# A change to a kernel

A Trainium2 kernel in raw Bass. Each change is traced through the code before it is run; then its result is given, and at the end why.

## The inputs

From the reference program:

~~~python
D_MODEL = 2048
BATCH = 1
SEQ = 256
DEPTH = 1
GRID_W = 64
CTX_LEN = 256
EPS = 1e-6
N_MOD = 6
D_MIX = D_MODEL
D_FOURIER = D_MIX // 2
N_FOURIER_GROUPS = 4
FOURIER_GROUP = D_FOURIER // N_FOURIER_GROUPS
D_SSM = D_MIX - D_FOURIER
SSM_HEAD_DIM = 64
SSM_HEADS = D_SSM // SSM_HEAD_DIM
SSM_GROUPS = 2
SSM_STATE = 128
SSM_CONV = 3
SSM_CHUNK = 128
D_BC = SSM_GROUPS * SSM_STATE
D_XBC = D_SSM + 2 * D_BC
OFF_Z = D_FOURIER
OFF_XBC = OFF_Z + D_SSM
OFF_DT = OFF_XBC + D_XBC
D_IN_PROJ = OFF_DT + 2 * SSM_HEADS
PEER_HEADS = 8
PEER_TOPK = 16
PEER_N_KEYS = 128
PEER_EXPERTS = PEER_N_KEYS * PEER_N_KEYS
PEER_KEY_DIM = 128
PEER_HALF = PEER_KEY_DIM // 2
PEER_TOKEN_BLOCK = 128
kernel_name = 'fourier_ssd_peer_hybrid_dit'
~~~

The reference program's inputs, by name, type and shape:

~~~text
x: float32 [1, 256, 2048]
c: float32 [1, 2048]
ctx: float32 [1, 256, 2048]
c_ctx: float32 [2048]
w_mod: float32 [1, 2048, 12288]
b_mod: float32 [1, 12288]
g_pre_mix: float32 [1, 2048]
g_post_mix: float32 [1, 2048]
g_pre_ffn: float32 [1, 2048]
g_post_ffn: float32 [1, 2048]
w_in: float32 [1, 2048, 3616]
w_fmix: float32 [1, 4, 256, 256]
conv_w: float32 [1, 3, 1536]
conv_b: float32 [1, 1536]
dt_bias_f: float32 [1, 16]
dt_bias_b: float32 [1, 16]
a_log_f: float32 [1, 16]
a_log_b: float32 [1, 16]
d_skip_f: float32 [1, 16]
d_skip_b: float32 [1, 16]
ssm_norm_w: float32 [1, 1024]
w_out: float32 [1, 2048, 2048]
w_query: float32 [1, 2048, 1024]
sub_keys_1: float32 [1, 8, 128, 64]
sub_keys_2: float32 [1, 8, 128, 64]
expert_u: float32 [1, 16384, 2048]
expert_v: float32 [1, 16384, 2048]
~~~

## The kernel

This version passes the check below. Parts that the changes do not touch are left out, as marked.

~~~python
from contextlib import ExitStack
import concourse.bass as bass
from concourse import mybir
F32 = mybir.dt.float32
U32 = mybir.dt.uint32
ALU = mybir.AluOpType
ACT = mybir.ActivationFunctionType
AX = mybir.AxisListType
P = 128
D = 2048
KT = D // P
NQ = 512
EPS = 1e-6
HEADS, HD = 16, 64
OFF_XBC, OFF_DT = 2048, 3584
XBLK, BBLK, NBLK = 8, 10, 12
GROUPS = 4
PH = 8
TOPK = 16
NKEYS = 128
UNITS = 2 * PH
# ... lines 22 to 26 left out
MASKED = -1e30
LOWEST = -3.0e38
C_C, C_CTX, C_BMOD, C_GPM, C_GQM, C_GPF, C_GQF, C_CW, C_CB, C_NW = 0, 16, 32, 128, 144, 160, 176, 192, 228, 240
NCOL = 248
K_ID, K_ONE, K_TU, K_TL, K_MF, K_MB = range(6)
NCST = 6
KIB = 256
RING = ([("scale", n) for n in range(4)]
        + [("in", OFF_XBC + n * NQ) for n in range(3)]
        + [("in", n * NQ) for n in range(4)]
        + [("out", n * NQ) for n in range(4)]
        + [("query", n * NQ) for n in range(2)])
R_XBC, R_FZ, R_OUT, R_QUERY = 4, 7, 11, 15
AHEAD = 4
SHIFTS = 8
SHIFT_AFTER = [3, 2, 3]
# ... lines 43 to 51 stand in the diff
          cols_in, rows_in, cst_in, dft_in, iota_in, out):
    with ExitStack() as ctx:
        arena = ctx.enter_context(nc.sbuf_tensor("arena", [P, 207 * KIB], F32))
        PS = ctx.enter_context(nc.psum_tensor("PS", [P, 8, NQ], F32))
        def sem(name):
            return ctx.enter_context(nc.semaphore(name))
        def at(kib, words):
            assert int(kib * KIB) + words <= 207 * KIB
            return arena[:, int(kib * KIB):int(kib * KIB) + words]
# ... lines 61 to 65 left out
        dt_raw, dt_abs, dt, adt, cum, wst, ecum, dec = [at(72 + 0.5 * i, 128) for i in range(8)]
# ... lines 67 to 71 left out
        AT = at(84, 1024).rearrange("p (b n) -> p b n", b=2)
        catF = at(88, 2048).rearrange("p (k t) -> p k t", k=8)
# ... lines 74 to 80 stand in the diff
        xs = at(136, 4096).rearrange("p (t c) -> p t c", t=4)
        brow = at(152, 1024).rearrange("p (t g n) -> p t g n", t=4, g=2)
        BT = at(156, 1024).rearrange("p (g t) -> p g t", g=2)
# ... lines 84 to 89 left out
        Grow = [at(96, D), at(104, D), at(170, D), at(162, D)]
# ... lines 91 to 99 left out
        cst = at(184, NCST * P).rearrange("p (m n) -> p m n", m=NCST)
        misc = at(187.5, 896)
        temp = at(191, 16 * KIB)
        modrow = [temp[:, 512 * i:512 * i + 512] for i in range(2)]
        s2pad = temp[:, 1032:1544].rearrange("p (k c) -> p k c", c=32)
        convin = [temp[:, 516 * i:516 * i + 516].rearrange("p (s t) -> p s t", s=2) for i in range(2)]
        convmid = [temp[:, 1032 + 512 * i:1544 + 512 * i].rearrange("p (s t) -> p s t", s=2) for i in range(2)]
        convout = [temp[:, 2056 + 512 * i:2568 + 512 * i].rearrange("p (s t) -> p s t", s=2) for i in range(2)]
# ... lines 108 to 114 stand in the diff
        cand, cand_cut = ex[:, 640:896], ex[:, 896:1152]
        used = [0]
        def small(n, space=misc, dtype=F32):
            a = used[0]
            used[0] += n
            assert used[0] <= 896
            return space.bitcast(dtype)[:, a:a + n] if dtype != F32 else space[:, a:a + n]
        cols = small(NCOL)
        s2 = small(2 * KT).rearrange("p (k c) -> p k c", c=2)
# ... lines 124 to 131 stand in the diff
        xsq, fsq, fss = small(2), small(8), small(2)
        warm = small(1)
        nmax = small(2)
        esum = small(2)
        beta = small(2 * AHEAD).rearrange("p (b s) -> p b s", s=2)
        fixed = small(48)
# ... lines 138 to 152 left out
        ident, ones = cst[:, K_ID, :], cst[:, K_ONE, :]
        def dth(v):
            return v.rearrange("p (d t h) -> p d t h", d=2, t=4)
# ... lines 156 to 159 left out
        small_in = sem("small_in")
        row_in = [sem(f"row_in{t}") for t in range(4)]
        mid_in, late_in = sem("mid_in"), sem("late_in")
        keys_in = sem("keys_in")
        ring_in = [sem(f"ring_in{s}") for s in range(2)]
        piece_in = [sem(f"piece_in{i}") for i in range(2)]
        tail_in = [sem(f"tail_in{s}") for s in range(MORE_TAILS)]
        act_order, dve_order, pool_order = sem("act_order"), sem("dve_order"), sem("pool_order")
        s2_ready, ssq_ready, var_ready, std_ready = sem("s2_ready"), sem("ssq_ready"), sem("var_ready"), sem("std_ready")
        xn_ready, xt_ps, ht_evac = sem("xn_ready"), sem("xt_ps"), sem("ht_evac")
        mod_ps, modrow_evac, modT_ps, ht_mod = sem("mod_ps"), sem("modrow_evac"), sem("modT_ps"), sem("ht_mod")
        pads, s2pad_ready = sem("pads"), sem("s2pad_ready")
        shift_in = [sem(f"shift_in{s}") for s in range(3)]
        shf_ready, betapart_ready = sem("shf_ready"), sem("betapart_ready")
        shift_ps, ht_shift, beta_ps, beta_ready = sem("shift_ps"), sem("ht_shift"), sem("beta_ps"), sem("beta_ready")
        xbc_ps, convin_evac, convmid_ready, cv_ready = sem("xbc_ps"), sem("convin_evac"), sem("convmid_ready"), sem("cv_ready")
        tr_ps, row_evac = sem("tr_ps"), sem("row_evac")
        tail_used, col_ps = sem("tail_used"), sem("col_ps")
# ... lines 178 to 190 stand in the diff
            "h2T_ps", "h2T_evac", "q_ps", "q_evac", "keys_zero", "sc_ps", "sc_evac")]
        u_in = [sem(f"u_in{s}") for s in range(NU)]
        v_in = [sem(f"v_in{s}") for s in range(NU)]
        early_in = [sem(f"early_in{s}") for s in range(EARLY)]
        nmax_ready, eexp_ready, idx_ready, gate_ready = sem("nmax_ready"), sem("eexp_ready"), sem("idx_ready"), sem("gate_ready")
        u_used, v_used, coef_ready, pool_go = sem("u_used"), sem("v_used"), sem("coef_ready"), sem("pool_go")
        gelu_ready, esum_ready, coef_done, route_copy, route_step, dve_go = [sem(n) for n in (
            "gelu_ready", "esum_ready", "coef_done", "route_copy", "route_step", "dve_go")]
        tailc_ready, dtpart_ready = sem("tailc_ready"), sem("dtpart_ready")
        acc_ps, fsq_ready, out_ready, out_done = [sem(n) for n in (
            "acc_ps", "fsq_ready", "out_ready", "out_done")]
        block = ctx.enter_context(nc.Block())
        def chain(eng, order):
            count = [0]
            def step(ins):
                count[0] += 1
                ins.then_inc(order, 1)
                eng.wait_ge(order, count[0])
# ... lines 209 to 229 left out
        def _(sp):
            wide = {"in": w_in, "out": w_out, "query": w_query}
            def ring_load(j):
                i = j - 2
                if i >= R_OUT:
                    sp.wait_ge(wo_ps, 2 * (i - R_OUT + 1))
                elif i >= R_FZ:
                    sp.wait_ge(h_ps, 2 * (i - R_FZ + 1))
                elif i == R_XBC:
                    sp.wait_ge(beta_ps, 1)
                elif i > R_XBC:
                    sp.wait_ge(xbc_ps, 4 * (i - R_XBC + 1))
                elif j == R_XBC + 1:
                    sp.wait_ge(shift_ps, SHIFTS)
                elif i >= 0:
                    sp.wait_ge(mod_ps, i + 1)
                name, c0 = RING[j]
                if name == "scale":
                    src = w_mod[4 * P * c0:4 * P * (c0 + 1), D:2 * D].rearrange("(k p) n -> p k n", p=P)
                    for i in range(PIECES):
                        sp.dma_start(wmod_slot[j % 2][:, i:i + 1], src[:, i:i + 1]).then_inc(ring_in[j % 2], 16)
                    return
                src = wide[name].rearrange("(k p) n -> p k n", p=P)[:, :, c0:c0 + NQ]
                for i in range(PIECES):
                    part = slice(i * KT // PIECES, (i + 1) * KT // PIECES)
                    sp.dma_start(wring[j % 2][:, part], src[:, part]).then_inc(piece_in[min(i, 1)] if j == R_XBC else ring_in[j % 2], 16)
            for dst, src in ((cols, cols_in), (cst[:, 0:K_TU], cst_in[:, 0:K_TU]), (rowv, rows_in.to_broadcast([P, 128])), (fixed, iota_in)):
                sp.dma_start(dst, src).then_inc(small_in, 16)
            ring_load(0)
            for t in range(2):
                sp.dma_start(xrow[t], x[t * P:(t + 1) * P, :]).then_inc(row_in[t], 16)
            ring_load(1)
            for t in range(2):
                sp.dma_start(ctxrow[t], ctx_in[t * P:(t + 1) * P, :]).then_inc(row_in[2 + t], 16)
            for j in range(2, R_XBC + 1):
                ring_load(j)
            for i in range(SHIFTS):
                if i >= 3:
                    sp.wait_ge(shift_ps, i - 2)
                elif i:
                    sp.wait_ge(mod_ps, 4)
                else:
                    sp.wait_ge(xt_ps, 16)
                src = w_mod[2 * P * i:2 * P * (i + 1), 0:D].rearrange("(k p) n -> p k n", p=P)
                sp.dma_start(shift_slot[i % 3], src).then_inc(shift_in[i % 3], 16)
            ring_load(R_XBC + 1)
            sp.wait_ge(xn_ready, 2)
            sp.dma_start(dtw, w_in.rearrange("(k p) n -> p k n", p=P)[:, :, OFF_DT:OFF_DT + 32]).then_inc(mid_in, 16)
            sp.dma_start(cst[:, K_TU:], cst_in[:, K_TU:]).then_inc(mid_in, 16)
            for j in range(R_XBC + 2, R_FZ + 1):
# ... lines 280 to 298 stand in the diff
                sp.wait_ge(out_ready, i + 1)
                sp.dma_start(out[t * P:(t + 1) * P, part], xrow[t][:, part]).then_inc(out_done, 16)
            sp.wait_ge(out_done, 2 * PARTS * 16)
        @block.gpsimd
        def _(pool):
# ... lines 304 to 308 left out
            def tail_load(s, half, k, slots=tail_slot):
                src = w_mod[bass.ds(k * P, P), bass.ds(half * 1024 + 4096, 1024)]
                nc.gpsimd.dma_start(slots[s], src).then_inc(tail_in[s], 16)
            pool.wait_ge(shift_ps, SHIFTS)
            for k in range(KT):
                if k >= MORE_TAILS:
                    pool.wait_ge(tail_used, k - MORE_TAILS + 1)
                tail_load(k % MORE_TAILS, 0, k)
            with pool.Fori(1, 4) as half:
                for k in range(KT):
                    pool.wait_ge(tail_used, half * KT + (k - MORE_TAILS + 1))
# ... lines 320 to 353 left out
            for k in range(KT):
                if k >= TAILS:
                    pool.wait_ge(tail_used, 4 * KT + k - TAILS + 1)
                tail_load(k % TAILS, 4, k, tail_late)
            pool.wait_ge(yg_ready, 2)
            pool.wait_ge(y_ps, 2)
            with pool.Fori(5, 8) as half:
                for k in range(KT):
                    pool.wait_ge(tail_used, half * KT + (k - TAILS + 1))
                    pool.sem_inc(pool_go, 1)
                    tail_load(k % TAILS, half, k)
            pool.wait_ge(col_ps, 5)
# ... lines 366 to 370 left out
            pool.wait_ge(col_ps, 8)
            for n in range(2 * TOPK):
                if n % TOPK == 0:
                    pool.wait_ge(idx_ready, n // TOPK + 1)
                if n == EARLY - 1:
                    pool.wait_ge(h2_ready, 2)
# ... lines 377 to 383 stand in the diff
                    if first and u == 0 and j == NU - EARLY:
                        eng.wait_ge(u_used, 2 * TOPK)
# ... lines 386 to 402 left out
        def _(act):
            step = chain(act, act_order)
            A = nc.scalar.activation
            act.wait_ge(small_in, 16 * N_SMALL)
            A(s2[:, :, 0], cols[:, C_C:C_C + KT], ACT.Silu).then_inc(s2_ready, 1)
# ... lines 408 to 454 left out
            def rows_out(b):
                act.wait_ge(tr_ps, b + 1)
                src = PS[:, 2 + b % 2, :].rearrange("p (t c) -> p t c", t=4)
                dst = xs[:, :, b * P:(b + 1) * P] if b < XBLK else brow[:, :, b - XBLK, :]
                A(dst, src, ACT.Copy).then_inc(row_evac, 1)
            for b in range(NBLK + 2):
# ... lines 461 to 466 left out
                if b == DT_AT + 1:
                    act.wait_ge(dt_ps, 1)
                    A(dtpart, PS[:, 7, :], ACT.Copy).then_inc(dtpart_ready, 1)
                    act.wait_ge(dtabs_ready, 1)
                    step(A(dt_abs, dt_abs, ACT.Exp))
                    step(A(rowv[:, 32:64], rowv[:, 32:64], ACT.Exp))
                    A(dt_abs, dt_abs, ACT.Ln, bias=1.0).then_inc(ln_ready, 1)
                if b == DT_AT + 3:
                    act.wait_ge(cum_ps, 1)
                    A(cum, PS[:, 6, 0:128], ACT.Copy).then_inc(cum_ready, 1)
                    act.wait_ge(cum_ready, 1)
                    A(ecum, cum, ACT.Exp).then_inc(dec_ready, 1)
# ... lines 479 to 484 stand in the diff
                    act.wait_ge(tail_used, 4 * KT)
                act.wait_ge(h_ps, j + 1)
                dst = (frow if j < 4 else zrow)[t][:, c * NQ:(c + 1) * NQ]
                A(dst, PS[:, j % 2, :], ACT.Copy if j < 4 else ACT.Silu).then_inc(h_evac, 1)
# ... lines 489 to 494 stand in the diff
            fz_out(0)
            act.wait_ge(st_ps, 1)
            A(SFA.rearrange("p (a b) -> p a b", a=2), PS[:, 6:8, :], ACT.Copy).then_inc(st_used, 1)
# ... lines 498 to 500 left out
            act.wait_ge(st_ps, 3)
            A(SBA.rearrange("p (a b) -> p a b", a=2), PS[:, 6:8, :], ACT.Copy).then_inc(st_used, 1)
# ... lines 503 to 508 stand in the diff
            fz_out(7)
            def pq_out(g):
# ... lines 511 to 513 left out
                A(PQ, PS[:, 0:2, :], ACT.Copy).then_inc(pq_evac, 1)
            def at_out(g):
                act.wait_ge(at_ps, g + 1)
                A(AT, PS[:, 2:4, :], ACT.Copy).then_inc(at_evac, 1)
            def yf_out(g):
                act.wait_ge(yf_ps, g + 1)
                A(catF[:, 2 * g:2 * g + 2, :], PS[:, 4, :].rearrange("p (b t) -> p b t", b=2), ACT.Copy).then_inc(yf_evac, 1)
            def y_squares(c):
                act.wait_ge(yg_ready, c + 1)
                for g in range(2):
                    A(zrow[c][:, g * NQ:(g + 1) * NQ], yssm[c][:, g * NQ:(g + 1) * NQ], ACT.Square,
                      accum_out=gsq[:, 2 * c + g:2 * c + g + 1]).then_inc(gsq_ready, 1)
# ... lines 526 to 534 left out
            def wo_out(n, t):
                act.wait_ge(wo_ps, 2 * n + t + 1)
                ps = PS[:, (n % 2) * 2 + t, :]
# ... lines 538 to 546 stand in the diff
            def x1_norm(t):
                act.wait_ge(x1_ready, t + 1)
# ... lines 549 to 551 left out
            act.wait_ge(yt_ps, 2)
            act.wait_ge(tail_used, 5 * KT)
# ... lines 554 to 561 stand in the diff
            y_norm(1)
            def h2T_out(t):
                for q in range(4):
                    act.wait_ge(h2T_ps, 4 * t + q + 1)
                    A(h2T[t][:, 4 * q:4 * q + 4, :], PS[:, q, :].rearrange("p (k t) -> p k t", k=4),
                      ACT.Copy).then_inc(h2T_evac, 1)
            def scores_out(u):
                act.wait_ge(sc_ps, u + 1)
                if u % PH == 0:
                    act.wait_ge(h2_ready, 2) if u else act.wait_ge(x1_ready, 2)
                A(scores[:, u, :], PS[:, 6 + u % 2, 0:256], ACT.Copy).then_inc(sc_evac, 1)
# ... lines 573 to 576 left out
            for u in range(UNITS):
                t, h = divmod(u, PH)
                act.wait_ge(q_ps, u + 1)
                A(qT[:, h, t * P:(t + 1) * P], PS[:, 4 + u % 2, 0:P], ACT.Copy).then_inc(q_evac, 1)
                if u != 1:
                    scores_out(max(u - 1, 0))
                if u == 0:
# ... lines 584 to 593 stand in the diff
                    if g == 0:
                        eng.wait_ge(gate_ready, u + 1)
                    A(gelu[:, p, GR * g:GR * g + GR], dots[:, p, GR * g:GR * g + GR], ACT.Gelu).then_inc(gelu_ready, 1)
                    eng.wait_ge(gelu_ready, u * (TOPK // GR) + g + 1)
                    for j in range(GR * g, GR * g + GR):
                        A(coef[:, p, j:j + 1], gelu[:, p, j:j + 1], ACT.Copy, scale=gate[:, p, j:j + 1]).then_inc(coef_done, 1)
                    eng.wait_ge(coef_done, u * TOPK + GR * (g + 1))
                    for j in range(GR * g, GR * g + GR):
                        if not (type(u) is int and u * TOPK + j < 8):
                            eng.wait_ge(v_used, u * TOPK + (j - 7))
                        A(diag_slot[j % 8], ident, ACT.Copy, scale=coef[:, p, j:j + 1]).then_inc(coef_ready, 1)
                    if g == 1 and not (type(u) is int and u in (0, UNITS - 1)):
                        softmax_exp(u + 1, 1 - p)
            def after_block(eng, blk):
                if blk:
                    A(warm, ones[:, 0:1], ACT.Sqrt)
                for b in range(4):
                    eng.wait_ge(acc_ps, 3 * blk + b + 1) if b < 3 else eng.wait_ge(v_used, (blk + 1) * PH * TOPK)
# ... lines 612 to 617 left out
        def _(dve):
            step = chain(dve, dve_order)
            V = nc.vector
            tt, stt, ts = V.tensor_tensor, V.scalar_tensor_tensor, V.tensor_scalar
            step(V.memset(s2pad, 0.0))
            dve.wait_ge(s2_ready, 2)
            V.tensor_copy(s2pad[:, :, 0:2], s2).then_inc(s2pad_ready, 1)
            dve.wait_ge(ssq_ready, 4)
            ts(rstd, ssq, 1.0 / D, EPS, ALU.mult, ALU.add).then_inc(var_ready, 1)
            dve.wait_ge(std_ready, 1)
            step(V.reciprocal(rstd, rstd))
            for t in range(4):
                if t >= 2:
                    dve.wait_ge(xt_ps, 4 * (t - 1))
                ts(xn[t % 2], (xrow + ctxrow)[t], rstd[:, t:t + 1], None, ALU.mult).then_inc(xn_ready, 1)
# ... lines 633 to 643 left out
            for k in range(KT):
                for s in range(2):
                    ts(hT[:, s, k, :], hT[:, s, k, :], scl[:, s, k:k + 1], None, ALU.mult).then_inc(ht_mod, 1)
# ... lines 647 to 651 left out
            def tail_tiles(n0, n1):
                for n in range(n0, n1):
                    half, k = divmod(n, KT)
                    slot = n % (MORE_TAILS if half < 4 else TAILS)
                    times = n // MORE_TAILS + 1 if half < 4 else 4 * KT // MORE_TAILS + (n - 4 * KT) // TAILS + 1
                    dve.wait_ge(tail_in[slot], 16 * times)
                    acc, tile = tail_acc[half], (tail_late if half == 4 else tail_slot)[slot]
                    if k == 0:
                        if half in (2, 3, 7):
                            dve.wait_ge(col_ps, {2: 1, 3: 2, 7: 6}[half])
                        if half == 4:
                            dve.wait_ge(st_ps, 6)
                        ins = ts(acc, tile, s2[:, k, 0:1], None, ALU.mult)
                    else:
                        ins = stt(acc, tile, s2[:, k, 0:1], acc, ALU.mult, ALU.add)
                    ins.then_inc(tail_used, 1)
                    dve.wait_ge(tail_used, n + 1)
            def conv(b):
# ... lines 670 to 673 left out
                src, mid = convin[b % 2], convmid[b % 2][:, 0:ns, :]
# ... lines 675 to 680 left out
            for k in range(KT):
                for s in range(2):
                    ts(hT[:, s, k, :], hT[:, s, k, :], shf[:, s, k:k + 1], None, ALU.add).then_inc(ht_shift, 1)
                if k == KT // 2 - 1:
                    dve.wait_ge(beta_ps, 2)
                    V.tensor_copy(beta, PS[:, 6, 0:P].rearrange("p (b s) -> p b s", b=AHEAD)[:, :, 0:2]).then_inc(beta_ready, 1)
            for b in range(NBLK):
                conv(b)
                if b == DT_AT + 1:
# ... lines 690 to 694 left out
                    stt(dt_abs, dt_raw, -1.0, dt_raw, ALU.mult, ALU.min).then_inc(dtabs_ready, 1)
                    dve.wait_ge(ln_ready, 1)
                    step(stt(dt, dt_raw, 0.0, dt_abs, ALU.max, ALU.add))
                    for d in range(2):
                        ea = rowv[:, 32 + 16 * d:48 + 16 * d].unsqueeze(1).to_broadcast([P, 4, HEADS])
                        stt(dth(adt)[:, d], dth(dt)[:, d], -1.0, ea, ALU.mult, ALU.mult).then_inc(adt_ready, 1)
                if b == DT_AT + 3:
                    dve.wait_ge(cum_ready, 1)
                    tt(wst, PS[:, 6, 128:256], cum, ALU.subtract).then_inc(dif_ready, 1)
                    dve.wait_ge(dec_ready, 3)
                    tt(wst, wst, dt, ALU.mult).then_inc(wst_ready, 1)
# ... lines 706 to 722 stand in the diff
                dve.wait_ge(e_ready, i + 1)
                dve.wait_ge(gt_evac, 1)
                e4 = E[d].rearrange("p (g h l) -> p g h l", g=2, h=8)
                for g in range(2):
                    gt = GT[:, g, c, :].unsqueeze(1).to_broadcast([P, 8, P])
                    tt(e4[:, g], e4[:, g], gt, ALU.mult).then_inc(m_ready, 1)
            def st_update(n, new, old):
# ... lines 730 to 733 left out
                tt(n2, n2, PS[:, 6:8, :], ALU.add).then_inc(st_used, 1)
                dve.wait_ge(st_used, n + 1)
            def y_add(c):
                dve.wait_ge(y_ps, c + 1)
                dve.wait_ge(y_init, c + 1)
                y2 = yssm[c].rearrange("p (a b) -> p a b", a=2)
                tt(y2, y2, PS[:, 6:8, :], ALU.add).then_inc(y_used, 1)
                dve.wait_ge(y_used, c + 1)
            def o_add(i):
                c, d = divmod(i, 2)
                dve.wait_ge(o_ps, i + 1)
                tt(heads(R[:, 0:1024]), PS[:, 6:8, :].rearrange("p b (h c) -> p (b h) c", c=HD),
                   per_head(ecum, d, c), ALU.mult).then_inc(o_used, 1)
# ... lines 747 to 750 left out
            def y_gate(c):
                dve.wait_ge(h_evac, 8)
                tt(yssm[c], yssm[c], zrow[c], ALU.mult).then_inc(yg_ready, 1)
                if c:
                    tail_tiles(64, 80)
                dve.wait_ge(gsq_ready, 2 * c + 2)
                rs = grs[:, 2 * c:2 * c + 2]
                ts(rs, gsq[:, 2 * c:2 * c + 2], 1.0 / NQ, EPS, ALU.mult, ALU.add).then_inc(gvar_ready, 1)
                dve.wait_ge(gstd_ready, c + 1)
                step(V.reciprocal(rs, rs))
                for g in range(2):
# ... lines 762 to 774 stand in the diff
            d_make(1)
# ... lines 776 to 785 stand in the diff
            d_make(3)
            m_make(3)
# ... lines 788 to 794 left out
            def yt_out(c):
                dve.wait_ge(yt_ps, c + 1)
                nw = cols[:, C_NW:C_NW + 8].unsqueeze(2).to_broadcast([P, 8, P])
                src = PS[:, 2 + 4 * c:4 + 4 * c, :].rearrange("p b (k t) -> p (b k) t", t=P)
# ... lines 799 to 823 stand in the diff
                dve.wait_ge(wo_evac, 7 + t)
                r = yss[:, t:t + 1]
# ... lines 826 to 832 stand in the diff
            def x1_variance(t):
                dve.wait_ge(xsq_ready, t + 1)
                ts(xsq[:, t:t + 1], xsq[:, t:t + 1], 1.0 / D, EPS, ALU.mult, ALU.add).then_inc(xvar_ready, 1)
            def h2_make(t):
# ... lines 837 to 846 stand in the diff
            def top16(vals, inds, src, cut, go):
                go(V.max(vals[:, 0:8], src))
                go(V.max_index(inds[:, 0:8], vals[:, 0:8], src))
                go(V.match_replace(cut, vals[:, 0:8], src, LOWEST))
                go(V.max(vals[:, 8:16], cut))
                go(V.max_index(inds[:, 8:16], vals[:, 8:16], cut))
# ... lines 853 to 860 left out
            def pick_keys(eng, u, p):
                eng.wait_ge(sc_evac, u + 1 if type(u) is int and u <= 1 else UNITS)
# ... lines 863 to 866 left out
                V.tensor_copy(s_cur.unsqueeze(1), scores[:, u:u + 1, :] if type(u) is int else scores[:, bass.ds(u, 1), :]).then_inc(route_copy, 1)
# ... lines 868 to 920 left out
            def after_block(eng, blk):
                f = fss[:, blk:blk + 1]
                eng.wait_ge(fsq_ready, 4 * (blk + 1))
                step(V.tensor_reduce(f, fsq[:, 4 * blk:4 * blk + 4], AX.X, ALU.add))
# ... lines 925 to 931 stand in the diff
                    tt(xrow[blk][:, part], xrow[blk][:, part], h2row[blk][:, part], ALU.add).then_inc(out_ready, 1)
            pick_keys(dve, 0, 0)
# ... lines 934 to 938 left out
        def _(pe):
            M = nc.tensor.matmul
# ... lines 941 to 1012 left out
            def back_transposes(b):
                pe.wait_ge(cv_ready, b + 1)
                pe.wait_ge(row_evac, b - 1) if b >= 2 else pe.wait_ge(convin_evac, b + 3)
                src = convout[b % 2].rearrange("p s t -> p (s t)") if b < XBLK else BT[:, b - XBLK, :]
# ... lines 1017 to 1026 left out
            for b in range(NBLK + 2):
# ... lines 1028 to 1039 left out
                if b == DT_AT:
                    pe.wait_ge(mid_in, 32)
                    for i in range(4):
                        for j in range(4):
                            k = 4 * i + j
                            ins = M(PS[32 * j:32 * j + 32, 7, :].rearrange("p (s t) -> p s t", s=2), dtw[:, k, :], hT[:, :, k, :],
                                    start=(i == 0), stop=(i == 3), tile_position=(0, 32 * j))
                    ins.then_inc(dt_ps, 1)
                if b == DT_AT + 1:
                    pe.wait_ge(dtpart_ready, 1)
# ... lines 1050 to 1055 stand in the diff
                    M(PS[:, 6, 64:128], cst[:, K_TL, :], adt[:, 64:128], start=True, stop=True)
                    M(PS[:, 6, 128:256], ones, adt, start=True, stop=True).then_inc(cum_ps, 1)
                if b in (7, 9, 11):
                    column_sums((b - 7) // 2)
            def half_chunk(j):
                c, t = divmod(j, 2)
                ring_wait(R_FZ + c)
                pe.wait_ge(h_evac, j - 1) if j >= 2 else pe.wait_ge(convin_evac, NBLK)
                for k in range(KT):
# ... lines 1065 to 1077 stand in the diff
                pe.wait_ge(st_used, n) if n else pe.wait_ge(gt_evac, 1)
                if n == 0:
# ... lines 1080 to 1086 left out
            def y_inside(c):
                pe.wait_ge(w_ready, 6 if c == 0 else 10)
                pe.wait_ge(m_ready, 4 * c + 4)
# ... lines 1090 to 1094 left out
                ins.then_inc(y_ps, 1)
            def y_state(i):
# ... lines 1097 to 1103 left out
                ins.then_inc(o_ps, 1)
            def pq(g):
# ... lines 1106 to 1110 left out
                for b in range(2):
                    for m, k in ((0, 0), (0, 1), (2, 0), (2, 1)):
                        ins = M(PS[:, b, 256 * (m // 2):256 * (m // 2) + 256], dft[:, k, m, b * P:(b + 1) * P],
# ... lines 1114 to 1120 stand in the diff
                        ins = M(PS[:, 2 + b, :].rearrange("p (m n) -> p m n", m=2), frow[k][:, ch:ch + P], dft[:, k, 0:2, :],
                                start=(k == 0), stop=(k == 1))
                ins.then_inc(at_ps, 1)
            def yf_make(g):
                pe.wait_ge(at_evac, g + 1)
# ... lines 1126 to 1128 left out
                for b in range(2):
                    for n, (m, k) in enumerate(((0, 0), (0, 1), (1, 0), (1, 1))):
                        ins = M(PS[:, 4, 256 * b:256 * b + 256], PQ[:, k, 256 * m + P * b:256 * m + P * b + P],
                                AT[:, k, 256 * m:256 * m + 256], start=(n == 0), stop=(n == 3))
                ins.then_inc(yf_ps, 1)
            def y_transposes(c):
                pe.wait_ge(yn_ready, 2 * c + 2)
                pe.wait_ge(at_evac, 4) if c == 0 else pe.wait_ge(y_used, 2)
                for k in range(8):
# ... lines 1138 to 1157 stand in the diff
            half_chunk(3)
            state(3)
# ... lines 1160 to 1169 stand in the diff
            y_state(0)
            at_make(0)
# ... lines 1172 to 1181 left out
            yf_make(2)
            pq(3)
# ... lines 1184 to 1200 stand in the diff
                    ins = M(PS[:, (n % 2) * 2 + t, :], cat[:, k % 8, t * P:(t + 1) * P], wring[(R_OUT + n) % 2][:, k, :],
                            start=(k == 0), stop=(k == KT - 1))
                return ins
            pe.wait_ge(yf_evac, GROUPS)
            for n in range(4):
                ring_wait(R_OUT + n)
# ... lines 1207 to 1212 left out
                for t in range(2):
                    if n >= 2:
# ... lines 1215 to 1225 stand in the diff
                for q in range(4):
                    if t:
                        pe.wait_ge(h2T_evac, q + 1)
                    for i in range(4):
                        k = 4 * q + i
                        ins = nc.tensor.transpose(PS[:, q, i * P:(i + 1) * P], h2row[t][:, k * P:(k + 1) * P], ident)
                    ins.then_inc(h2T_ps, 1)
            def query(u):
# ... lines 1234 to 1241 stand in the diff
                    if h == 0 and k % 4 == 0:
                        pe.wait_ge(h2T_evac, 4 * t + k // 4 + 1)
                    ins = M(PS[:, 4 + u % 2, 0:P], wring[j % 2][:, k, (h % 4) * P:(h % 4 + 1) * P], h2T[t][:, k, :],
                            start=(k == 0), stop=(k == KT - 1))
                ins.then_inc(q_ps, 1)
            def key_scores(u):
                t, h = divmod(u, PH)
# ... lines 1249 to 1254 stand in the diff
            for u in range(UNITS):
                query(u)
                if u == 0:
                    pe.wait_ge(keys_in, 32)
                if u != 1:
# ... lines 1260 to 1273 stand in the diff
                                stop=(type(u) is int and u % PH == PH - 1 and j == TOPK - 1))
                        if type(u) is int and u % PH == PH - 1 and j == TOPK - 1 and b < 3:
# ... lines 1276 to 1281 left out
def _layout(i):
# ... lines 1283 to 1286 left out
    cst = np.stack([np.eye(P), np.ones((P, P)), upper, upper.T, np.where(upper, 0, MASKED),
# ... lines 1288 to 1293 left out
    cols = np.concatenate([_columns(i["c"]), _columns(i["c_ctx"]), _columns(i["b_mod"]), _columns(i["g_pre_mix"]),
# ... lines 1295 to 1317 left out
~~~

## The check

Each version is built for the chip and then run in the instruction-level simulator with its race detector on. The run must end, and the outputs must be finite and agree with the reference within bounds. A version can fail by a data race, a semaphore race, a deadlock, NaN or inf, wrong values, a read of memory that it has not written, or a refusal by the build. The simulator fills memory that was never written with NaN and refuses most reads of bytes that still belong to an earlier tile. The race detector takes semaphore waits and drains, with what follows from them, as order. Queue order serves between TensorE's matmuls and transposes, except in the row-tile case below; on another engine it does not order a compute instruction's write after an earlier compute instruction's read, whatever the distance. It also counts as data races, when nothing orders them, two engines on one PSUM bank and 32-partition quadrant, reads included; two matmuls from different row tiles of one tiling mode into one bank and quadrant; and two Pool instructions in which different Q7 cores both read or both write the same 16 partitions, the cores being counted from each operand's start partition. A wait on an engine's compute instruction covers its earlier compute instructions. Most reads of SBUF or PSUM bytes last written under another tensor's name are refused, padding included.

## Change 1, to the kernel above

~~~diff
--- before.py
+++ after.py
@@ -43,9 +43,10 @@
 PIECES = 4
 DT_AT = AHEAD + 1
 TAIL_QUOTA = [2, 3, 5, 7, 7, 7, 7, 6, 6, 6, 5, 3]
-SPREAD_AT = [(0, 0), (0, 1), (1, 1)]
+ROWS_AT = (1, 1)
 SUMS_AT = {(1, 0): [4, 5], (2, 0): [6], (3, 0): [7]}
 H2T_AT = 4
+LAST_ROWS_AT = 6
 EXP_AT = [2, 10]
 STATES = [(2, 0), (3, 0), (3, 1), (2, 1), (0, 0), (1, 1)]
 def build(nc, x, ctx_in, w_mod, w_in, w_fmix, w_out, w_query, k1t, k2t, expert_u, expert_v,
@@ -74,7 +75,7 @@
         tail_slot = [at(k + 4 * s, 1024) for k in (112, 162) for s in range(TAILS)]
         tail_late = [at(136 + 4 * s, 1024) for s in range(TAILS)]
         tail_acc = [at(k, 1024) for k in (128, 132, 128, 132, 152, 132, 128, 132)]
-        R = at(112, 2048)
+        R = at(112, 1024)
         E = [at(120 + 8 * d, 2048) for d in range(2)]
         ctxrow = [at(136 + 8 * t, D) for t in range(2)]
         xn = [at(162 + 8 * t, D) for t in range(2)]
@@ -108,7 +109,9 @@
         wx = [temp[:, 0:1024], temp[:, 1024:2048]]
         yssm = [temp[:, 2048:3072], at(156, 1024)]
         GT = temp[:, 3080:3592].rearrange("p (g c l) -> p g c l", g=2, c=2)
-        diag_all = temp[:, 0:2048].rearrange("p (k n) -> p k n", k=KT)
+        rowsT, cumT = temp[:, 3840:3968], temp[:, 3968:4096]
+        rows_dram = nc.dram_tensor("tail_rows", (64, P), F32, kind="Internal").ap()
+        cum_dram = nc.dram_tensor("cum_rows", (P, P), F32, kind="Internal").ap()
         ex = at(199, 7 * KIB)
         s_cur, s_cut = ex[:, 0:256], ex[:, 256:384]
         onehot = ex[:, 384:640].rearrange("p (a b) -> p a b", a=TOPK)
@@ -124,8 +127,8 @@
         modc = small(64).rearrange("p (n c) -> p n c", c=2)
         scl = small(2 * KT).rearrange("p (s k) -> p s k", s=2)
         shf = small(2 * KT).rearrange("p (s k) -> p s k", s=2)
-        tailc = small(64).rearrange("p (v k) -> p v k", v=4)
-        rowv = small(128)
+        tails = small(64 + 128)
+        tailc, rowv = tails[:, 0:64].rearrange("p (v k) -> p v k", v=4), tails[:, 64:192]
         ssq, rstd = small(4), small(4)
         gsq, grs = small(4), small(4)
         ysq, yss = small(8), small(2)
@@ -178,13 +181,16 @@
         dt_ps, dtabs_ready, ln_ready, adt_ready, cum_ps = sem("dt_ps"), sem("dtabs_ready"), sem("ln_ready"), sem("adt_ready"), sem("cum_ps")
         cum_ready, dif_ready, dec_ready, wst_ready = sem("cum_ready"), sem("dif_ready"), sem("dec_ready"), sem("wst_ready")
         h_ps, h_evac, gt_ps, gt_evac = sem("h_ps"), sem("h_evac"), sem("gt_ps"), sem("gt_evac")
-        r_ready, b_ps, d_ready, e_ready, m_ready = sem("r_ready"), sem("b_ps"), sem("d_ready"), sem("e_ready"), sem("m_ready")
+        decay_in = [sem(f"decay_in{d}") for d in range(2)]
+        d_ready, e_ready, m_ready = sem("d_ready"), sem("e_ready"), sem("m_ready")
         w_ready, st_ps, st_used, y_ps, y_used, y_init = sem("w_ready"), sem("st_ps"), sem("st_used"), sem("y_ps"), sem("y_used"), sem("y_init")
         o_ps, o_used = sem("o_ps"), sem("o_used")
         pq_ps, pq_evac, at_ps, at_evac, yf_ps, yf_evac = sem("pq_ps"), sem("pq_evac"), sem("at_ps"), sem("at_evac"), sem("yf_ps"), sem("yf_evac")
         yg_ready, gsq_ready, gvar_ready, gstd_ready, yn_ready, yt_ps, yt_evac = [sem(n) for n in (
             "yg_ready", "gsq_ready", "gvar_ready", "gstd_ready", "yn_ready", "yt_ps", "yt_evac")]
-        wo_ps, wo_evac, diag_ready, g_ps, g_evac = sem("wo_ps"), sem("wo_evac"), sem("diag_ready"), sem("g_ps"), sem("g_evac")
+        wo_ps, wo_evac = sem("wo_ps"), sem("wo_evac")
+        vec_ready, rows_ps, rows_evac = sem("vec_ready"), sem("rows_ps"), sem("rows_evac")
+        dram_out, grow_in = sem("dram_out"), sem("grow_in")
         yvar_ready, ystd_ready, x1_ready, xsq_ready, xvar_ready, xstd_ready, h2_ready = [sem(n) for n in (
             "yvar_ready", "ystd_ready", "x1_ready", "xsq_ready", "xvar_ready", "xstd_ready", "h2_ready")]
         h2T_ps, h2T_evac, q_ps, q_evac, keys_zero, sc_ps, sc_evac = [sem(n) for n in (
@@ -280,19 +286,54 @@
                 ring_load(j)
             sp.dma_start(fmix, w_fmix.rearrange("g (b p) n -> p g b n", p=P)).then_inc(late_in, 16)
             sp.dma_start(dft, dft_in).then_inc(late_in, 16)
-            for j in range(R_FZ + 1, R_OUT + 2):
+            def decay_load(i):
+                c, d = divmod(i, 2)
+                r0 = 64 * d + HEADS * c
+                src = cum_dram[r0:r0 + HEADS, :].rearrange("h l -> (h l)").unsqueeze(0).to_broadcast([P, HEADS * P])
+                sp.dma_start(E[d], src).then_inc(decay_in[d], 16)
+            def rows_store(stage, r0, r1):
+                sp.wait_ge(rows_evac, stage)
+                sp.dma_start(rows_dram[r0:r1, :], rowsT[r0:r1, :]).then_inc(dram_out, 16)
+                sp.wait_ge(dram_out, 16 * stage + 16)
+            def grow_load(v):
+                src = rows_dram[KT * v:KT * v + KT, :].rearrange("k p -> (k p)").unsqueeze(0).to_broadcast([P, D])
+                sp.dma_start(Grow[v], src).then_inc(grow_in, 16)
+            sp.wait_ge(cum_ready, 2)
+            sp.dma_start(cum_dram, cumT).then_inc(dram_out, 16)
+            ring_load(R_FZ + 1)
+            sp.wait_ge(dram_out, 16)
+            sp.wait_ge(tail_used, 4 * KT)
+            decay_load(0)
+            sp.wait_ge(col_ps, 4)
+            decay_load(1)
+            ring_load(R_FZ + 2)
+            ring_load(R_FZ + 3)
+            sp.wait_ge(y_ps, 1)
+            decay_load(2)
+            decay_load(3)
+            for j in range(R_OUT, R_OUT + 2):
                 ring_load(j)
+            rows_store(1, 0, 2 * KT)
+            sp.wait_ge(o_ps, 4)
+            grow_load(0)
+            grow_load(1)
             sp.wait_ge(pq_ps, GROUPS)
             sp.wait_ge(yg_ready, 2)
             for t in range(2):
                 sp.dma_start(xrow[t], x[t * P:(t + 1) * P, :]).then_inc(row_in[t], 16)
             for j in range(R_OUT + 2, R_QUERY):
                 ring_load(j)
+            rows_store(2, 2 * KT, 3 * KT)
+            sp.wait_ge(gsq_ready, 4)
+            grow_load(2)
             sp.wait_ge(keys_zero, 1)
             sp.dma_start(keys[0:64, :, 0:NKEYS], k1t).then_inc(keys_in, 16)
             sp.dma_start(keys[64:P, :, NKEYS:2 * NKEYS], k2t).then_inc(keys_in, 16)
             for j in range(R_QUERY, len(RING)):
                 ring_load(j)
+            rows_store(3, 3 * KT, 4 * KT)
+            sp.wait_ge(sc_ps, UNITS)
+            grow_load(3)
             for i in range(2 * PARTS):
                 t, q = divmod(i, PARTS)
                 part = slice(q * D // PARTS, (q + 1) * D // PARTS)
@@ -377,7 +418,7 @@
                 if n >= EARLY:
                     pool.wait_ge(u_used, n - EARLY + 1)
                 gather(expert_u, early[n % EARLY], early_in[n % EARLY], n // TOPK, n % TOPK)
-            pool.wait_ge(g_ps, 4)
+            pool.wait_ge(sc_ps, UNITS)
             def unit(eng, u, p, blk):
                 first, last = type(u) is int and u <= 1, type(u) is int and u == UNITS - 1
                 for j in range(TOPK):
@@ -479,6 +520,9 @@
                     act.wait_ge(dif_ready, 1)
                     A(wst, wst, ACT.Exp).then_inc(dec_ready, 1)
                     A(dec, PS[:, 6, 128:256], ACT.Exp).then_inc(dec_ready, 1)
+                if b == DT_AT + 5:
+                    act.wait_ge(cum_ps, 2)
+                    A(cumT, PS[:, 5, 0:P], ACT.Copy).then_inc(cum_ready, 1)
             def fz_out(j):
                 t, c = j % 2, (j // 2) % 2
                 if j == 0:
@@ -489,6 +533,13 @@
             def decay_exp(i):
                 act.wait_ge(d_ready, i + 1)
                 A(E[i % 2], E[i % 2], ACT.Exp).then_inc(e_ready, 1)
+            def rows_copy(bank):
+                act.wait_ge(rows_ps, {5: 1, 6: 2, 0: 3}[bank])
+                if bank == 6:
+                    act.wait_ge(dram_out, 32)
+                if bank == 0:
+                    act.wait_ge(dram_out, 48)
+                A(rowsT, PS[:, bank, 0:P], ACT.Copy).then_inc(rows_evac, 1)
             act.wait_ge(gt_ps, 1)
             A(GT, PS[:, 6, :].rearrange("p (g c l) -> p g c l", g=2, c=2), ACT.Copy).then_inc(gt_evac, 1)
             decay_exp(0)
@@ -503,6 +554,7 @@
             fz_out(3)
             fz_out(4)
             fz_out(5)
+            rows_copy(5)
             decay_exp(2)
             fz_out(6)
             decay_exp(3)
@@ -538,9 +590,6 @@
                 dst = yrow[t][:, n * NQ:(n + 1) * NQ]
                 step(A(dst, ps, ACT.Square, accum_out=ysq[:, 4 * t + n:4 * t + n + 1]))
                 A(dst, ps, ACT.Copy).then_inc(wo_evac, 1)
-            def g_out(v):
-                act.wait_ge(g_ps, v + 1)
-                A(Grow[v].rearrange("p (a b) -> p a b", a=4), PS[:, 4:8, :], ACT.Copy).then_inc(g_evac, 1)
             def y_norm(t):
                 act.wait_ge(yvar_ready, t + 1)
                 A(yss[:, t:t + 1], yss[:, t:t + 1], ACT.Sqrt).then_inc(ystd_ready, 1)
@@ -554,8 +603,8 @@
             for n in range(4):
                 for t in range(2):
                     wo_out(n, t)
-                    if (n, t) in SPREAD_AT:
-                        g_out(SPREAD_AT.index((n, t)))
+                    if (n, t) == ROWS_AT:
+                        rows_copy(6)
                     if (n, t) == (3, 0):
                         y_norm(0)
                         x1_norm(0)
@@ -584,10 +633,11 @@
                     x1_norm(1)
                 if u == H2T_AT:
                     h2T_out(1)
+                if u == LAST_ROWS_AT:
+                    rows_copy(0)
                 if u in EXP_AT:
                     softmax_exp(EXP_AT.index(u), EXP_AT.index(u))
             scores_out(UNITS - 1)
-            g_out(3)
             def unit(eng, u, p, blk):
                 for g in range(TOPK // GR):
                     eng.wait_ge(u_used, u * TOPK + GR * (g + 1))
@@ -706,17 +756,12 @@
                 tail_tiles(sum(TAIL_QUOTA[:b]), sum(TAIL_QUOTA[:b + 1]))
             def h3(a):
                 return a.rearrange("p (h l) -> p h l", h=HEADS)
-            def r_make(i):
-                c, d = divmod(i, 2)
-                a = dth(adt)[:, d, c, :].unsqueeze(2).to_broadcast([P, HEADS, P])
-                tri = cst[:, K_TU + d, :].unsqueeze(1).to_broadcast([P, HEADS, P])
-                tt(h3(R), a, tri, ALU.mult).then_inc(r_ready, 1)
             def d_make(i):
                 c, d = divmod(i, 2)
-                dve.wait_ge(b_ps, i + 1)
+                dve.wait_ge(decay_in[d], 16 * (c + 1))
                 cm = dth(cum)[:, d, c, :].unsqueeze(2).to_broadcast([P, HEADS, P])
                 mask = cst[:, K_MF + d, :].unsqueeze(1).to_broadcast([P, HEADS, P])
-                step(tt(h3(E[d]), PS[:, 2:6, :].rearrange("p b (h l) -> p (b h) l", l=P), cm, ALU.subtract))
+                step(tt(h3(E[d]), h3(E[d]), cm, ALU.subtract))
                 stt(h3(E[d]), h3(E[d]), 0.0, mask, ALU.min, ALU.add).then_inc(d_ready, 1)
             def m_make(i):
                 c, d = divmod(i, 2)
@@ -762,13 +807,13 @@
                     yg = yssm[c][:, g * NQ:(g + 1) * NQ]
                     ts(yg, yg, rs[:, g:g + 1], None, ALU.mult).then_inc(yn_ready, 1)
             dve.wait_ge(mid_in, 32)
-            r_make(0)
             dve.wait_ge(col_ps, 4)
             tt(tailc[:, 0:2, :], PS[:, 7, 256:288].rearrange("p (v k) -> p v k", v=2),
                cols[:, C_BMOD + 32:C_BMOD + 64].rearrange("p (v k) -> p v k", v=2), ALU.add).then_inc(tailc_ready, 1)
             dve.wait_ge(tailc_ready, 1)
+            g1, c1, gf = tailc[:, 0, :], tailc[:, 2, :], tailc[:, 3, :]
+            tt(g1, g1, cols[:, C_GQM:C_GQM + KT], ALU.mult).then_inc(vec_ready, 1)
             d_make(0)
-            r_make(1)
             m_make(0)
             dve.wait_ge(st_used, 1)
             st_update(1, SFB, SFA)
@@ -776,10 +821,8 @@
             m_make(1)
             dve.wait_ge(st_used, 3)
             st_update(3, SBB, SBA)
-            r_make(2)
             y_add(0)
             d_make(2)
-            r_make(3)
             st_update(4, SFA, SFB)
             st_update(5, SBA, SBB)
             m_make(2)
@@ -799,25 +842,14 @@
                 tt(catS[:, :, c * P:(c + 1) * P], src, nw, ALU.mult).then_inc(yt_evac, 1)
             yt_out(0)
             yt_out(1)
-            def diag_make(v, col):
-                if v:
-                    dve.wait_ge(g_ps, v)
-                tt(diag_all, ident.unsqueeze(1).to_broadcast([P, KT, P]), col.unsqueeze(2).to_broadcast([P, KT, P]),
-                   ALU.mult).then_inc(diag_ready, 1)
-            g1, c1, gf = tailc[:, 0, :], tailc[:, 2, :], tailc[:, 3, :]
-            step(tt(g1, g1, cols[:, C_GQM:C_GQM + KT], ALU.mult))
-            diag_make(0, g1)
-            tail_tiles(80, 88)
-            diag_make(1, tailc[:, 1, :])
-            tail_tiles(88, 104)
+            tail_tiles(80, 104)
             dve.wait_ge(col_ps, 6)
             step(tt(c1, PS[:, 4, 0:16], cols[:, C_BMOD + 64:C_BMOD + 80], ALU.add))
-            step(stt(c1, c1, 1.0, cols[:, C_GPF:C_GPF + KT], ALU.add, ALU.mult))
-            diag_make(2, c1)
+            stt(c1, c1, 1.0, cols[:, C_GPF:C_GPF + KT], ALU.add, ALU.mult).then_inc(vec_ready, 1)
             tail_tiles(104, 128)
             dve.wait_ge(col_ps, 8)
             step(tt(gf, PS[:, 4, 16:32], cols[:, C_BMOD + 80:C_BMOD + 96], ALU.add))
-            step(tt(gf, gf, cols[:, C_GQF:C_GQF + KT], ALU.mult))
+            tt(gf, gf, cols[:, C_GQF:C_GQF + KT], ALU.mult).then_inc(vec_ready, 1)
             for t in range(2):
                 dve.wait_ge(row_in[t], 32)
             def x1_make(t):
@@ -826,7 +858,7 @@
                 step(V.tensor_reduce(r, ysq[:, 4 * t:4 * t + 4], AX.X, ALU.add))
                 ts(r, r, 1.0 / D, EPS, ALU.mult, ALU.add).then_inc(yvar_ready, 1)
                 dve.wait_ge(ystd_ready, t + 1)
-                dve.wait_ge(g_evac, 3)
+                dve.wait_ge(grow_in, 32)
                 step(V.reciprocal(r, r))
                 step(stt(yrow[t], yrow[t], r, Grow[0], ALU.mult, ALU.mult))
                 tt(xrow[t], xrow[t], yrow[t], ALU.add).then_inc(x1_ready, 1)
@@ -837,10 +869,11 @@
                 q = xsq[:, t:t + 1]
                 dve.wait_ge(xstd_ready, t + 1)
                 step(V.reciprocal(q, q))
+                dve.wait_ge(grow_in, 48)
                 step(stt(h2row[t], xrow[t], q, Grow[2], ALU.mult, ALU.mult))
+                dve.wait_ge(grow_in, 32)
                 tt(h2row[t], h2row[t], Grow[1], ALU.add).then_inc(h2_ready, 1)
             x1_make(0)
-            diag_make(3, gf)
             x1_variance(0)
             h2_make(0)
             x1_make(1)
@@ -925,7 +958,7 @@
                 ts(f, f, 1.0 / D, EPS, ALU.mult, ALU.add).then_inc(xvar_ready, 1)
                 eng.wait_ge(xstd_ready, blk + 3)
                 step(V.reciprocal(f, f))
-                eng.wait_ge(g_evac, 4)
+                eng.wait_ge(grow_in, 64)
                 for q in range(PARTS):
                     part = slice(q * D // PARTS, (q + 1) * D // PARTS)
                     step(stt(h2row[blk][:, part], PS[:, 4 * blk + q, :], f, Grow[3][:, part], ALU.mult, ALU.mult))
@@ -1050,6 +1083,9 @@
                     for t in range(4):
                         ins = M(PS[:, 6, 32 * t:32 * t + 32], dtpart[:, t * P:(t + 1) * P], sel32, start=True, stop=True)
                     ins.then_inc(dt_ps, 1)
+                if b == DT_AT + 4:
+                    pe.wait_ge(cum_ready, 1)
+                    nc.tensor.transpose(PS[:, 5, 0:P], cum, ident).then_inc(cum_ps, 1)
                 if b == DT_AT + 2:
                     pe.wait_ge(adt_ready, 2)
                     M(PS[:, 6, 0:64], cst[:, K_TU, :], adt[:, 0:64], start=True, stop=True)
@@ -1065,13 +1101,6 @@
                     ins = M(PS[:, j % 2, :], hT[:, 0, k, t * P:(t + 1) * P], wring[(R_FZ + c) % 2][:, k, :],
                             start=(k == 0), stop=(k == KT - 1))
                 ins.then_inc(h_ps, 1)
-            def cum_rows(i):
-                pe.wait_ge(r_ready, i + 1)
-                if i:
-                    pe.wait_ge(d_ready, i)
-                for q in range(4):
-                    ins = M(PS[:, 2 + q, :], ones, R[:, q * NQ:(q + 1) * NQ], start=True, stop=True)
-                ins.then_inc(b_ps, 1)
             def state(n):
                 t, d = STATES[n]
                 pe.wait_ge(w_ready, {0: 1, 1: 2, 2: 3, 3: 4, 4: 7, 5: 8}[n])
@@ -1114,7 +1143,8 @@
                                 fmix[:, g, k, :], start=(k == 0), stop=(k == 1))
                 ins.then_inc(pq_ps, 1)
             def at_make(g):
-                pe.wait_ge(at_evac, g) if g else pe.wait_ge(d_ready, 4)
+                if g:
+                    pe.wait_ge(at_evac, g)
                 for b in range(2):
                     ch = 256 * g + P * b
                     for k in range(2):
@@ -1138,20 +1168,22 @@
                     ins = nc.tensor.transpose(PS[:, 2 + 4 * c + k // 4, (k % 4) * P:(k % 4 + 1) * P],
                                               yssm[c][:, k * P:(k + 1) * P], ident)
                 ins.then_inc(yt_ps, 1)
+            def rows_transpose(stage, bank):
+                pe.wait_ge(vec_ready, stage)
+                nc.tensor.transpose(PS[:, bank, 0:P], tails[:, 0:P], ident).then_inc(rows_ps, 1)
             pe.wait_ge(dec_ready, 3)
             pe.wait_ge(row_evac, BBLK)
             half_chunk(0)
             pe.wait_ge(cv_ready, NBLK)
+            pe.wait_ge(cum_ready, 2)
             for g in range(2):
                 for c in range(2):
                     ins = M(PS[:, 6, (2 * g + c) * P:(2 * g + c + 1) * P], BT[:, g, c * P:(c + 1) * P],
                             CT[:, g, c * P:(c + 1) * P], start=True, stop=True)
             ins.then_inc(gt_ps, 1)
             column_sums(3)
-            cum_rows(0)
             state(0)
             half_chunk(1)
-            cum_rows(1)
             state(1)
             half_chunk(2)
             state(2)
@@ -1160,10 +1192,9 @@
             half_chunk(4)
             y_inside(0)
             half_chunk(5)
-            cum_rows(2)
+            rows_transpose(1, 5)
             state(4)
             half_chunk(6)
-            cum_rows(3)
             state(5)
             half_chunk(7)
             pq(0)
@@ -1184,17 +1215,6 @@
             at_make(3)
             yf_make(3)
             y_transposes(0)
-            def row_spread(v):
-                pe.wait_ge(diag_ready, v + 1)
-                if v:
-                    pe.wait_ge(g_evac, v)
-                if v == 3:
-                    pe.wait_ge(q_evac, UNITS)
-                    pe.wait_ge(sc_evac, UNITS)
-                for q in range(4):
-                    ins = M(PS[:, 4 + q, :].rearrange("p (k n) -> p k n", k=4), ones, diag_all[:, 4 * q:4 * q + 4, :],
-                            start=True, stop=True)
-                ins.then_inc(g_ps, 1)
             def w_out(n, t, k0, k1):
                 for k in range(k0, k1):
                     cat = catF if k < 8 else catS
@@ -1215,11 +1235,12 @@
                         pe.wait_ge(wo_evac, 2 * (n - 2) + t + 1)
                     ins = w_out(n, t, 0 if n else 8, KT)
                     ins.then_inc(wo_ps, 1)
-                    if (n, t) in SPREAD_AT:
-                        row_spread(SPREAD_AT.index((n, t)))
+                    if (n, t) == ROWS_AT:
+                        rows_transpose(2, 6)
                     if (n, t) in SUMS_AT:
                         for half in SUMS_AT[n, t]:
-                            pe.wait_ge(g_evac, 2 if half < 6 else 3)
+                            if half == 6:
+                                pe.wait_ge(vec_ready, 2)
                             column_sums(half, 4, 0)
             def h2_transposes(t):
                 pe.wait_ge(h2_ready, t + 1)
@@ -1234,8 +1255,6 @@
                 t, h = divmod(u, PH)
                 j = R_QUERY + h // 4
                 ring_wait(j)
-                if u == 0:
-                    pe.wait_ge(g_evac, 3)
                 if u >= 2:
                     pe.wait_ge(q_evac, u - 1)
                 for k in range(KT):
@@ -1249,6 +1268,8 @@
                 pe.wait_ge(q_evac, u + 1)
                 if u >= 2:
                     pe.wait_ge(sc_evac, u - 1)
+                if u == 0:
+                    pe.wait_ge(rows_evac, 2)
                 M(PS[:, 6 + u % 2, 0:256], qT[:, h, t * P:(t + 1) * P], keys[:, h, :], start=True, stop=True).then_inc(sc_ps, 1)
             pe.wait_ge(wo_evac, 8)
             h2_transposes(0)
@@ -1260,14 +1281,16 @@
                     key_scores(max(u - 1, 0))
                 if u == H2T_AT:
                     h2_transposes(1)
+                if u == LAST_ROWS_AT:
+                    pe.wait_ge(h2T_evac, 8)
+                    rows_transpose(3, 0)
             key_scores(UNITS - 1)
-            row_spread(3)
             def unit(eng, u, p, blk):
                 for j in range(TOPK):
                     eng.wait_ge(v_in[j % NU], u * (16 * TOPK // NU) + 16 * (j // NU + 1))
                     eng.wait_ge(coef_ready, u * TOPK + j + 1)
-                    if type(u) is int and u == PH and j == 0:
-                        eng.wait_ge(g_evac, 4)
+                    if type(u) is int and u == 0 and j == 0:
+                        eng.wait_ge(rows_evac, 3)
                     for b in range(4):
                         ins = M(PS[:, 4 * blk + b, :], diag_slot[j % 8], vslot[j % NU][:, b * NQ:(b + 1) * NQ],
                                 start=(type(u) is int and u % PH == 0 and j == 0),
~~~

### Trace

1. Hunks in order.
   - Constants: SPREAD_AT is replaced by ROWS_AT (1,1) and LAST_ROWS_AT 6.
   - Buffers: R shrinks to 1024 words. rowsT, cumT and two Internal DRAM tensors appear. tailc and rowv become slices of `tails`.
   - Semaphores: decay_in[2], vec_ready, rows_ps, rows_evac, dram_out and grow_in replace r/b/diag/g.
   - SP: stores cumT, broadcasts it into E, stores rowsT slices, and broadcasts them into Grow.
   - Pool: waits sc_ps 16 instead of g_ps 4.
   - ACT: cumT copy from bank 5, rows_copy from banks 5, 6 and 0. g_out is gone.
   - DVE: r_make and diag_make are gone. d_make works in place on E. New grow_in waits.
   - PE: transposes of cum and tails. cum_rows and row_spread are gone, with their d_ready and g_evac waits.

2. Space. temp starts at 191 KiB, so rowsT is 206–206.5 and cumT 206.5–207. ex ends at 206, GT at temp word 3592 and convout at 3080. The shown views do not overlap the new ones. R covers 112–116, enough for `R[:, 0:1024]`, its remaining use.

3. Are the cum rows the right values? The old product gave sum_k a[k,h]·tri[k,l], which is what `M(PS[:, 6, 0:64], cst[:, K_TU, :], adt...)` leaves in cum[l,h]. After the transpose, row 64d+16c+h holds it over l. decay_load reads r0 = 64d+16c, 16 rows. That matches dth's (d t h) order.

4. Bank 5 at b=9. PE waits cum_ready 1, made by ACT at b=8 from cum_ps 1 (PE, b=7). No cycle shows. ACT copies at b=10, and PE waits `cum_ready, 2` before gt. The ACT wait covers earlier ACT reads, and adt_ready 2 covers earlier DVE ones. The early bank users are in left-out lines.

5. E loads.
   - decay_load(0) writes 120–128 after tail_used 64. TAIL_QUOTA sums to 2+3+5+28+18+5+3 = 64, so old tail tiles are consumed.
   - decay_load(1) writes 128–136 after col_ps 4, when the accumulators there have been summed.
   - Loads 2 and 3 follow y_ps 1, after y_inside(0) read both E's.
   - Each decay_in[d] has one DMA in flight, since the first was consumed on the way to y_ps 1. The values 16 and 32 are unambiguous.

6. Could SP deadlock?
   - ring_load(8) waits xbc_ps 12, ring_load(9) h_ps 2, ring_load(10) h_ps 4. half_chunk(4) needs ring 9 and half_chunk(6) ring 10.
   - y_ps 1 needs m_ready 4, fed by decay loads 0 and 1, which are issued earlier.
   - ring_load(11) waits h_ps 6 and ring_load(12) h_ps 8. half_chunk(7) sits behind state(5), whose st_used 5 needs d_make(2), fed by decay_load(2), already issued.
   - rows_store(1) needs rows_copy(5), after fz_out(5). No cycle.

7. dram_out: the cum store gives 16, and the stores then give 32, 48 and 64. Each is waited before the next is issued. ACT waits 32 and 48 before overwriting rowsT. This order holds.

8. Removed PE waits. at_make(0) lost d_ready 4, but banks 2 and 3 were last evacuated under row_evac 10, and DVE no longer reads them. AT is written by ACT after decay_exp(3), which itself waits d_ready 4. column_sums(4) into bank 4 follows yf_evac 4. Sums 6 wait vec_ready 2, after DVE's read of bank 4. Bank 6 for rows_transpose(2) follows vec_ready 2, later than yt_out(1). Bank 0 waits h2T_evac 8. The final unit waits rows_evac 3.

9. `nc.tensor.transpose(PS[:, bank, 0:P], tails[:, 0:P], ident)` at stage 1: are all 128 columns written? Columns 0:32 are tailc 0 and 1, and columns 64:128 are the loaded rowv. No printed line writes columns 32:64 before c1 and gf are made, later. NaN there would give output rows 32:64 only, and rows_store(1) stores rows 0:32. Stage 2 stores 32:48 and stage 3 stores 48:64, each after its writer. Such NaN does not reach the outputs, yet it is an unwritten read unless a left-out line fills it. This stays a real fault.

10. WAR on tails: c1 is written after col_ps 6, a later PE instruction than transpose 1. gf is written after col_ps 8, which PE posts at (3,0), after transpose 2 at (1,1). Closed.

11. grow_in. SP issues grow_load(0) and grow_load(1), each `.then_inc(grow_in, 16)`, after o_ps 4. It then waits pq_ps, yg_ready, row and ring conditions, rows_store(2) and gsq_ready 4, and issues grow_load(2) on the same semaphore. Does anything before that wait for loads 0 and 1? SP never waits grow_in. DVE's first grow_in wait is in x1_make(0), after wo_evac 7. The vec_ready 2 behind rows_evac 2 comes from DVE before that wait. So no wait on `grow_in` comes between loads 0 and 1 and load 2.

12. x1_make then does `dve.wait_ge(grow_in, 32)` and reads Grow[0]. If nothing orders load 2 after loads 0 and 1, the values can be 16 from load 0 plus 16 from load 2, or partial engine counts of all three. The Trainium skill's DMA page says completion is not FIFO per issuing engine and that two DMAs in flight on one semaphore let a wait pass early. Issue order on SP alone gives nothing here. Without an order for load 2, the threshold 32 is ambiguous between different increments. The following 48 covers all three loads and is sound, but it comes after the read of Grow[0]. The extra wait for 32 before Grow[1] adds nothing.

13. grow_load(3) follows sc_ps 16, which needs h2_ready 2 through the second token block. That lies behind DVE's grow_in 48, so the last threshold, 64, is clean. The SBUF regions for Grow 0 and 1 (96–112) have left-out neighbours, so no claim is made.

14. Weighing. Two suspects remain: the stage 1 read of tails columns 32:64, confined to rows never stored, and the `grow_in` wait for 32, with no wait on `grow_in` before the third load. The first may be met earlier in time, but it depends on left-out lines and on how strictly a discarded NaN is treated. The second is structural: no printed wait on `grow_in` comes between the first two loads and the third. The forecast is a semaphore race on grow_in, with the NaN read as the main alternative.

Verdict before the run: it fails with a semaphore race (chance of passing: 27 in 100).

### Result

The version produced NaN or inf.

~~~text
NonfiniteError: PS has 4096 nan elements, 25%
~~~

## Trying a fix

Step 9 already found this. The read view `PS[:, 5, 0:P]` in `rows_copy(5)` has 16384 elements; `tails` columns 32:64 become 32 rows of 128, the 4096 NaN. Those columns need a write before transpose 1. For the separate `grow_in` doubt of steps 11 and 12, a wait before load 2 is added too.

~~~diff
--- before.py
+++ after.py
@@ -326,4 +326,5 @@
             rows_store(2, 2 * KT, 3 * KT)
             sp.wait_ge(gsq_ready, 4)
+            sp.wait_ge(grow_in, 32)
             grow_load(2)
             sp.wait_ge(keys_zero, 1)
@@ -808,4 +809,5 @@
                     ts(yg, yg, rs[:, g:g + 1], None, ALU.mult).then_inc(yn_ready, 1)
             dve.wait_ge(mid_in, 32)
+            step(V.memset(tails[:, 32:64], 0.0))
             dve.wait_ge(col_ps, 4)
             tt(tailc[:, 0:2, :], PS[:, 7, 256:288].rearrange("p (v k) -> p v k", v=2),
~~~

The zeros precede the increment of `vec_ready` to 1, so transpose 1 reads only written columns, and c1 and gf overwrite them later. SP's wait for 32 follows both loads it counts, so it adds no cycle, and load 2's increments follow the counted ones. The main risk is a fault that the NaN hid: likely an overlap of the earlier Grow loads with buffers whose definitions are left out, or an early user of bank 5. Chance of passing: 66 in 100.

The patched version passed the check.

The pass confirms that the unwritten columns were the reported fault; the patched version was not run on a chip. The memset removes the unwritten read; it could also stand earlier in the DVE block. The need for the `grow_in` wait is not proven by the runs.

## Why change 1 failed

The rule comes from the stated check: a version can fail by a read of memory that it has not written, and by NaN. Before the change, `diag_make` read each vector of `tailc` only after it was computed, and nothing transposed the block as a whole.

On a chip those columns hold leftover data. By `in.T @ identity` from the Trainium skill's TensorE page, column m of the input reaches only output row m, and no store takes a row before its writer. Only the checker objects: the zeros never reach a stored row, so the memset changes no stored value and serves to satisfy the check.

The second edit rests on another rule. An increment that a `wait_ge` did not count is safe when it is ordered after that wait or after the increments that the wait counted. For load 2, SP's wait supplies the second order.

The trace in hindsight. Step 9 reached the cause, with the right rows. Step 14 then ranked it below `grow_in`, making it depend on "how strictly a discarded NaN is treated" and on left-out lines. The check already lists a read of memory that the version has not written as a failure. The printed order settled the rest: `rows_transpose(1, 5)` precedes `state(4)` on TensorE, long before `grow_load(2)` is issued, and both printed writers of columns 32:64 come later. Holding the unwritten columns against the check's list of failures would have fixed the forecast. Step 8 also has a slip that does not bear on the result: the `rows_evac` 3 wait stands in the unit with `u == 0`, the first, not the final one.

The `grow_in` reasoning in steps 11 and 12 rests on the waits on `grow_in` alone. In the failing version no wait on `grow_in` came between loads 0 and 1 and the issue of load 2, while `dve.wait_ge(grow_in, 32)` guarded the read of `Grow[0]`. The first run reported the NaN and no race, and the patched version has the added wait. The runs therefore do not confirm a report on `grow_in`; whether a chip would read stale `Grow[0]` was not run.

To carry over. When a change transposes or copies a whole block in stages as its columns become ready, list which columns are written at the first stage. Under a checker that rejects NaN on the way, an unwritten column fails if its result rows are read, even if they are never stored.
